# Two-layer transformer with neighbourhood, latent and differential attention and gated FFNs

A Trainium2 kernel in Tile, and a series of changes to it. Each change is traced through the code, then its result is given.

The activations `x` stay in SBUF as eight transposed tiles of 640 token columns, and each layer runs `ffn`, `attention` and `ffn` over them with `Boundary` norms between. `Stream` loads weight slabs by DMA from the sync queue into two `raw` slots and splits each half into a high and a low float32r tile, from which `mm3` makes three accumulating matmuls per product. Scores, products and transposes go through four one-bank `p` tiles and two two-bank `s2` tiles of PSUM, which fill its eight banks; the scalar and vector engines evacuate them, and GpSimd works on SBUF only. `BG` mixes the matmuls of the conditioning chunks into this work, and `fills` holds projections that are issued between attention heads. Nearly all working tiles share the 72 slots of tag `t`, and Tile derives the waits from each tile's writers and readers.

## The inputs

The reference program's inputs, by name, type and shape:

~~~text
x_prompt: float32 [1, 128, 1024]
x_sample: float32 [1, 512, 1024]
cache_mla_ckv: float32 [1, 2, 128, 128]
cache_mla_krope: float32 [1, 2, 128, 32]
cache_diff_k: float32 [1, 2, 4, 128, 64]
cache_diff_v: float32 [1, 2, 4, 128, 64]
cache_nat_k: float32 [1, 2, 8, 128, 64]
cache_nat_v: float32 [1, 2, 8, 128, 64]
c: float32 [1, 1024]
c_ctx: float32 [1024]
w_ada: float32 [2, 1024, 9216]
b_ada: float32 [2, 9216]
ffn1_norm: float32 [2, 1024]
ffn1_w_gate: float32 [2, 1024, 2816]
ffn1_w_up: float32 [2, 1024, 2816]
ffn1_w_down: float32 [2, 2816, 1024]
mix_norm: float32 [2, 1024]
w_in: float32 [2, 1024, 2720]
mla_q_norm: float32 [2, 256]
mla_w_uq: float32 [2, 256, 384]
mla_kv_norm: float32 [2, 128]
mla_w_ukv: float32 [2, 128, 512]
diff_lambda_q1: float32 [2, 32]
diff_lambda_k1: float32 [2, 32]
diff_lambda_q2: float32 [2, 32]
diff_lambda_k2: float32 [2, 32]
diff_subln: float32 [2, 64]
nat_rpb: float32 [2, 8, 15, 31]
w_out: float32 [2, 1024, 1024]
ffn2_norm: float32 [2, 1024]
ffn2_w_gate: float32 [2, 1024, 2816]
ffn2_w_up: float32 [2, 1024, 2816]
ffn2_w_down: float32 [2, 2816, 1024]
final_norm: float32 [1024]
~~~

## The kernel

This version passes the check below. Parts that the changes do not touch are left out, as marked.

~~~python
import math
import numpy as np
import concourse.bass as bass
import concourse.tile as tile
from concourse import mybir
F32 = mybir.dt.float32
F32R = mybir.dt.float32r
AF = mybir.ActivationFunctionType
ALU = mybir.AluOpType
AX = mybir.AxisListType
PSUM = bass.MemoryType.PSUM
L = 2
D = 1024
ND = 8
FF = 2816
NF = FF // 128
TOK = 640
S = 512
A0, A1 = 0, 384
B0, B1 = 384, 640
GR = ((A0, A1), (B0, B1))
PARTS = (((0, 384, 0),), ((384, 512, 0), (512, 640, 1)))
HALF = 640
SLAB = 2 * HALF
CHUNKS = ((0, 8), (8, 16), (16, 22))
EPS = 1e-6
MLA_SCALE = 96 ** -0.5
DIFF_SCALE = 32 ** -0.5
NAT_SCALE = 0.125
C_CQ, C_DQ, C_DK, C_DV, C_NQ, C_NK, C_NV = 0, 416, 672, 928, 1184, 1696, 2208
LA = {"ffn": 4, "attn": 1}
def ffn_segments(l, w):
    segs = []
    def gu(f, p):
        for k in range(ND):
            segs.append(((l, w, p, f, k), 128, (w + ("g" if p == "G" else "u"), l, k * 128, f * 128)))
    def down(c):
        for d in range(ND):
            for f in range(*CHUNKS[c]):
                segs.append(((l, w, "D", f, d), 128, (w + "d", l, f * 128, d * 128)))
    for f in range(NF):
        gu(f, "G")
        if f == 8:
            down(0)
        if f == 16:
            down(1)
        gu(f, "U")
    down(2)
    return segs
def attn_segments(l):
    segs = []
    def cols(tag, c0, width):
        for k in range(ND):
            segs.append(((l, tag, k), width, ("w_in", l, k * 128, c0)))
    cols("t1", C_CQ, 416)
    cols("nv0", C_NV, 256)
# ... lines 57 to 94 left out
def build(tc, I, O):
# ... lines 96 to 99 left out
    pc = es.enter_context(tc.tile_pool(name="pc", bufs=1))
    pu = es.enter_context(tc.tile_pool(name="pu", bufs=1))
    pp = es.enter_context(tc.tile_pool(name="pp", bufs=1, space=PSUM))
    es.enter_context(tc.manual_schedule())
    cnt = [0]
    def nm(s):
        cnt[0] += 1
        return f"{s}_{cnt[0]}"
    NT = 72
    def T(n=TOK, dt=F32):
        return pu.tile([128, n], dt, tag="t", name=nm("t"), bufs=NT)
    def HL(n=TOK):
        return T(n, F32R), T(n, F32R)
    def SM(n=16):
        return pu.tile([128, n], F32, tag="sm", name=nm("sm"), bufs=16)
    def P1(shape=(512,), dt=F32):
        return pp.tile([128] + list(shape), dt, tag="p", name=nm("p"), bufs=4)
    def P2(shape=(2, 512)):
        return pp.tile([128] + list(shape), F32, tag="s2", name=nm("s2"), bufs=2)
    V, A, G, PE = nc.vector, nc.scalar, nc.gpsimd, nc.tensor
    f32 = lambda ap: ap.bitcast(F32)
    def const(name, shape, dt=F32):
        return pc.tile([128] + shape, dt, name=name)
    c2 = const("c2", [ND, 2])
    nc.sync.dma_start(c2, I["c2"])
    vec = const("vec", [72])
    nc.sync.dma_start(vec, I["vec"])
    ident = const("ident", [128])
    nc.sync.dma_start(ident, I["ident"])
    x = [T() for d in range(ND)]
    for d in range(ND):
        nc.sync.dma_start(x[d], I["xT"][d])
    bada = const("bada", [L, 9, ND, 2])
    G.dma_start(bada, I["bada"])
    lamv = const("lamv", [L, 4, 32])
    G.dma_start(lamv, I["lamv"])
    krt = const("krt", [2, 4, 32])
    G.dma_start(krt, I["krt"])
    blk = const("blk", [2])
    G.dma_start(blk, I["blk"])
    ones = const("ones", [128])
    G.memset(ones, 1.0)
    mhalf = const("mhalf", [16])
    G.memset(mhalf, -0.5)
    ind = const("ind", [2, 2])
    G.memset(ind, 0.0)
    G.memset(ind[:, 0, 0:1], 1.0)
    G.memset(ind[:, 1, 1:2], 1.0)
    indr = const("indr", [2, 2], F32R)
    A.copy(indr, ind)
    adav = [const(f"adav{l}", [9, ND, 2]) for l in range(L)]
    neglam = const("neglam", [L])
    subg = const("subg", [L])
    vbase = lambda l: 24 * 0 + 30 * l
    gain = {("f1", l): vec[:, 30 * l:30 * l + 8] for l in range(L)}
    for l in range(L):
        gain["mix", l] = vec[:, 30 * l + 8:30 * l + 16]
        gain["f2", l] = vec[:, 30 * l + 16:30 * l + 24]
    qn = lambda l, c: vec[:, 30 * l + 24 + c:30 * l + 25 + c]
    kvn = lambda l: vec[:, 30 * l + 26:30 * l + 27]
    sub = lambda l: vec[:, 30 * l + 27:30 * l + 28]
    fin = vec[:, 60:68]
    A.activation(c2, c2, AF.Silu)
    class Stream:
        def __init__(self):
            self.raw, self.hl = {}, {}
            self.nd = self.ns = 0
            self.la = LA["ffn"]
        def dma_to(self, p):
            while self.nd <= min(p, (len(used) - 1) // 2):
                t = pu.tile([128, SLAB], F32, tag="raw", name=nm("raw"), bufs=2)
                i = 2 * self.nd
                n = HALF + used[i + 1] if i + 1 < len(used) else used[i]
                nc.sync.dma_start(t[:, :n], I["W"][self.nd, :, :n])
                self.raw[self.nd] = t
                self.nd += 1
        def split_to(self, s):
            while self.ns <= min(s, len(used) - 1):
                i = self.ns
                self.dma_to(i // 2 + (i % 2))
                o, n = HALF * (i % 2), used[i]
                r = self.raw[i // 2][:, o:o + n]
                h, lo = HL()
                A.copy(h[:, :n], r)
                V.tensor_tensor(lo[:, :n], r, f32(h[:, :n]), ALU.subtract)
                self.hl[i] = (h, lo)
                self.ns += 1
        def get(self, key):
            s, o, w = pos[key]
            self.split_to(s + self.la)
            h, lo = self.hl[s]
            return h[:, o:o + w], lo[:, o:o + w]
    W = Stream()
    def mm3(out, a, b, start, stop):
        PE.matmul(out, a[0], b[0], start=start, stop=False)
        PE.matmul(out, a[0], b[1], start=False, stop=False)
        PE.matmul(out, a[1], b[0], start=False, stop=stop)
    ada_raw = {}
    def ada_load(l, c, k):
        if (l, c, k) not in ada_raw:
            t = T(512)
            nc.sync.dma_start(t, I["ADA"][l, c, k])
            ada_raw[l, c, k] = t
# ... lines 203 to 246 left out
    def ada_chunk_pe(l, c):
        ps = P1()
        for k in range(ND):
            t = ada_raw.pop((l, c, k))
            PE.matmul(ps[0:2, :], c2[:, k, :], t, start=(k == 0), stop=(k == ND - 1))
            yield
        yield from ada_rows(l, c, ps)
    class Background:
        def __init__(self):
            self.todo = [(0, c) for c in range(4, 18)] + [(1, c) for c in range(18)]
            self.cur = None
            self.done = set()
            self.limit = (0, 17)
        def step(self, n=1):
            for _ in range(n):
                if self.cur is None:
                    if not self.todo:
                        return
                    if self.todo[0] > self.limit:
                        return
                    key = self.todo.pop(0)
                    self.cur = (key, ada_chunk(*key, ahead=self.todo[0] if key != self.limit and self.todo else None))
                try:
                    next(self.cur[1])
                except StopIteration:
                    self.done.add(self.cur[0])
                    self.cur = None
        def finish(self):
            while self.cur is not None:
                self.step()
        def require(self, l, c):
            if (l, c) <= (0, 1):
                return
            while (l, 2 * c + 1) not in self.done:
                self.step()
    BG = Background()
    class Norm:
        def __init__(self, g):
            self.g = g
            self.c0, self.c1 = GR[g]
            self.n = self.c1 - self.c0
            self.acc = None
        def sq(self, d):
            t = T(self.n)
            A.activation(t, x[d][:, self.c0:self.c1], AF.Square)
            if self.acc is None:
                self.acc = t
            else:
                V.tensor_tensor(self.acc, self.acc, t, ALU.add)
        def stats(self):
            nt = self.n // 128
            ps = P1((nt, 2))
            for j in range(nt):
                PE.matmul(ps[:, j, :], self.acc[:, j * 128:(j + 1) * 128], ones[:, 0:2], start=True, stop=True)
            rs = SM(nt)
            V.tensor_scalar(rs, ps[:, :, 0], 1.0 / D, EPS, ALU.mult, ALU.add)
            G.tensor_tensor(rs, rs, mhalf[:, 0:nt], ALU.pow)
            self.dg = T(self.n)
            for j in range(nt):
                V.tensor_scalar(self.dg[:, j * 128:(j + 1) * 128], ident, rs[:, j:j + 1], None, ALU.mult)
        def bcast(self):
            self.bc = P1((self.n,))
            PE.matmul(self.bc, ones, self.dg, start=True, stop=True)
        def apply(self, d, hT, sc, sh):
            xn = T(self.n)
            V.tensor_tensor(xn, self.bc, x[d][:, self.c0:self.c1], ALU.mult)
            y = T(self.n)
            for a, b, v in PARTS[self.g]:
                A.activation(y[:, a - self.c0:b - self.c0], xn[:, a - self.c0:b - self.c0], AF.Identity,
                             bias=sh[:, d, v:v + 1], scale=sc[:, d, v:v + 1])
            h = hT[d][0][:, self.c0:self.c1]
            A.copy(h, y)
            V.tensor_tensor(hT[d][1][:, self.c0:self.c1], y, f32(h), ALU.subtract)
        def final(self, d):
            xn = T(self.n)
            V.tensor_tensor(xn, self.bc, x[d][:, self.c0:self.c1], ALU.mult)
            y = T(self.n)
            A.activation(y, xn, AF.Identity, scale=fin[:, d:d + 1])
            G.dma_start(O["yT"][d][:, self.c0:self.c1], y)
    class Boundary:
        def __init__(self, l, w):
            self.l, self.w = l, w
            self.na, self.nb = Norm(0), Norm(1)
            self.hT = {}
        def ap(self, n, d):
            if self.w == "final":
                n.final(d)
                return
            if d not in self.hT:
                self.hT[d] = HL()
            i = ("f1", "mix", "f2").index(self.w)
            BG.require(self.l, 3 * i + 1)
            n.apply(d, self.hT, adav[self.l][:, 3 * i + 1], adav[self.l][:, 3 * i])
        def under_b(self, d):
            n = self.na
            if d == 0:
                n.stats()
            elif d == 2:
                n.bcast()
            elif d >= 3:
                lo, hi = ((0, 2), (2, 4), (4, 6), (6, 8))[d - 3] if d < 7 else (8, 8)
                for e in range(lo, hi):
                    self.ap(n, e)
        def hooks(self):
            def second():
                self.nb.bcast()
                for d in range(ND):
                    self.ap(self.nb, d)
            return [self.nb.stats, second]
    def update(d, g, ps, gate):
        for a, b, v in PARTS[g]:
            V.scalar_tensor_tensor(x[d][:, a:b], ps[:, a - GR[g][0]:b - GR[g][0]], gate[:, d, v:v + 1],
                                   x[d][:, a:b], ALU.mult, ALU.add)
    def hcols(hT, k, c0, c1):
        return hT[k][0][:, c0:c1], hT[k][1][:, c0:c1]
    def ffn(l, w, bound, nbound, rate):
        W.la = LA['ffn']
        hT = bound.hT
# ... lines 365 to 367 left out
        def gu(f, p, g, ps):
            for k in range(ND):
                mm3(ps, W.get((l, w, p, f, k)), hcols(hT, k, *GR[g]), k == 0, k == ND - 1)
        sil = {}
        def silu(f, g, ps):
            if f not in sil:
                sil[f] = T()
            A.activation(sil[f][:, GR[g][0]:GR[g][1]], ps, AF.Silu)
        def post(f, g, ps):
            c0, c1 = GR[g]
            if f not in aT:
                aT[f] = HL()
            a = sil[f][:, c0:c1]
            V.tensor_tensor(a, ps, a, ALU.mult)
            A.copy(aT[f][0][:, c0:c1], a)
            V.tensor_tensor(aT[f][1][:, c0:c1], a, f32(aT[f][0][:, c0:c1]), ALU.subtract)
        def hook():
            if hooks:
                hooks.pop(0)()
        def down_mm(d, g, c):
            ps = P1((GR[g][1] - GR[g][0],))
            f0, f1 = CHUNKS[c]
            for f in range(f0, f1):
                mm3(ps, W.get((l, w, "D", f, d)), hcols(aT, f, *GR[g]),
                    f == f0, f == f1 - 1)
            update(d, g, ps, gate)
        def down(c):
            for d in range(ND):
                for g in range(2):
                    down_mm(d, g, c)
                BG.step(rate)
            for f in range(*CHUNKS[c]):
                del aT[f]
# ... lines 401 to 445 left out
    def attention(l, bound, nbound):
        W.la = LA['attn']
        hT = bound.hT
        hooks = bound.hooks()
        def hook():
            if hooks:
                hooks.pop(0)()
        nkc, nvc = T(512), T(512)
        nc.sync.dma_start(nkc, I["nctx"][l, 0])
        nc.sync.dma_start(nvc, I["nctx"][l, 1])
        def feat(tag, g):
            ps = P1((GR[g][1] - GR[g][0],))
            for k in range(ND):
                mm3(ps, W.get((l, tag, k)), hcols(hT, k, *GR[g]), k == 0, k == ND - 1)
            return ps
        def tokmm(tag, c0, width, k0=0):
            ps = P1((width,))
            for k in range(ND):
                wh, wl = W.get((l, tag, k))
                hh, hl = hcols(hT, k, c0, c0 + 128)
                PE.matmul(ps, hh, wh, start=(k == 0), stop=False)
                PE.matmul(ps, hl, wh, start=False, stop=False)
                PE.matmul(ps, hh, wl, start=False, stop=(k == ND - 1))
            return ps
        def split(h, lo, src, scale=None):
            if scale is None:
                A.copy(h, src)
                V.tensor_tensor(lo, src, f32(h), ALU.subtract)
            else:
                A.activation(h, src, AF.Copy, scale=scale)
                V.scalar_tensor_tensor(lo, src, scale, f32(h), ALU.mult, ALU.subtract)
        def vsplit(src):
            t = pu.tile([128, 4, 2, 64], F32R, tag="t", name=nm("v"), bufs=NT)
            split(t[:, :, 0], t[:, :, 1], src.rearrange("p (h d) -> p h d", h=4))
            return t
        def PQ(dt=F32):
            return pu.tile([128, 128], dt, tag="pqk", name=nm("pqk"), bufs=12)
        fills = []
        def fill(n=1):
            for _ in range(n):
                if fills:
                    fills.pop(0)[1]()
        def require(name):
            while any(f[0] == name for f in fills):
                fill()
        def soft(parts, scale, nt):
            mx, sm = SM(nt), SM(nt)
            for i, (ps, out, ax) in enumerate(parts):
                V.tensor_reduce(mx[:, i:i + 1], ps, ax, ALU.max)
            nmx = SM(nt)
            V.tensor_scalar(nmx, mx, -scale, None, ALU.mult)
            for i, (ps, out, ax) in enumerate(parts):
                A.activation(out, ps, AF.Exp, bias=nmx[:, i:i + 1], scale=scale, accum_out=sm[:, i:i + 1])
            return sm
        def recip(sm, nt):
            rc = SM(nt)
            V.reciprocal(rc, sm)
            return rc
        vN = {}
        vPn = T(512)
        Qn, Kn, QPn, KPn = {}, {}, {}, {}
        oT = {}
        of = {}
        def nv_tile(hf, j):
            ps = tokmm(f"nv{hf}", j * 128, 256)
            if j < 4:
                vN[hf, j] = vsplit(ps)
            else:
                A.copy(vPn[:, hf * 256:(hf + 1) * 256], ps)
                vN[hf, 4] = vsplit(nvc[:, hf * 256:(hf + 1) * 256])
                if hf == 1:
                    G.dma_start(O["nv"][l], vPn)
        def nq(i, g):
            ps = feat(f"nq{i}", g)
            if g == 0:
                Qn[i] = HL(S)
                split(Qn[i][0][:, 0:384], Qn[i][1][:, 0:384], ps, NAT_SCALE)
            else:
                split(Qn[i][0][:, 384:512], Qn[i][1][:, 384:512], ps[:, 0:128], NAT_SCALE)
                QPn[i] = PQ()
                A.activation(QPn[i], ps[:, 128:256], AF.Copy, scale=NAT_SCALE)
        def nk(i, g):
            ps = feat(f"nk{i}", g)
            if g == 0:
                K = Kn[i] = HL()
                split(K[0][:, 0:256], K[1][:, 0:256], ps[:, 0:256])
                split(K[0][:, 384:512], K[1][:, 384:512], ps[:, 256:384])
                split(K[0][:, 256:384], K[1][:, 256:384], nkc[:, i * 128:(i + 1) * 128])
            else:
                K = Kn[i]
                split(K[0][:, 512:640], K[1][:, 512:640], ps[:, 0:128])
                KPn[i] = PQ()
                A.copy(KPn[i], ps[:, 128:256])
                G.dma_start(O["nkT"][l, i], KPn[i])
        bias = {}
        def load_bias(h):
            bias[h] = T(), T(512)
            nc.sync.dma_start(bias[h][0], I["nbias"][l, h, :, 0:640])
            nc.sync.dma_start(bias[h][1], I["nbias"][l, h, :, 640:1152])
        def krange(K, part, rows, cb):
            k = K[part][rows[0]:rows[1]]
            if cb == 0:
                return k[:, 0:384]
            if cb == 1:
                return k[:, 0:512]
            if cb == 2:
                return k[:, 128:640].rearrange("p (b a k) -> p a b k", a=2, b=2)
            return k[:, 256:640]
        NK = (384, 512, 512, 384)
        BR = ((0, 0, 384), (1, 0, 512), (1, 0, 512), (0, 256, 640))
        KT = {4: ((0, 2), (1, 2), (2, 2), (3, 0)), 0: ((0, 0), (1, 0)), 1: ((0, 1), (1, 1), (2, 0)),
              2: ((1, 3), (2, 1), (3, 1)), 3: ((2, 3), (3, 2))}
        QR = {4: (0, 512), 0: (0, 256), 1: (0, 384), 2: (128, 512), 3: (256, 512)}
# ... lines 559 to 583 left out
        def nat_norm(h):
            st = nat[h]
            rc = recip(st["sm"], 4)
            for cb in range(4):
                t = st["P"][cb]
                G.tensor_scalar(t, t, rc[:, cb:cb + 1], 1.0, ALU.mult, ALU.mult)
        def nat_T(h):
# ... lines 591 to 594 left out
            for grp in ((1,), (4,), (0, 3), (2,)):
                ps = P1()
                o = 0
                for kt in grp:
                    st["PT"][kt] = (hl, c0) = place[kt]
                    o0 = o
                    for cb, p in KT[kt]:
                        PE.transpose(ps[:, o:o + 128], st["P"][cb][:, p * 128:(p + 1) * 128], ident)
                        o += 128
                    split(hl[0][:, c0:c0 + o - o0], hl[1][:, c0:c0 + o - o0], ps[:, o0:o])
        def nat_PV(h):
            i, hd = h // 2, h % 2
            st = nat.pop(h)
            ps = P1()
            order = (4, 1, 0, 3, 2)
            for n, kt in enumerate(order):
                pt, o = st["PT"][kt]
                q0, q1 = QR[kt]
                lhs = vN[h // 4, kt][:, h % 4].rearrange("p a d -> p (a d)")
                for part in range(2):
                    PE.matmul(ps[:, q0:q1], lhs, pt[part][:, o:o + q1 - q0],
                              start=(n + part == 0), stop=(n == 4 and part == 1), skip_group_check=True)
            if ("n", i) not in of:
                of["n", i] = T()
            tb = T(512)
            A.copy(tb[0:64], ps[64:128])
            V.tensor_tensor(of["n", i][64 * hd:64 * hd + 64, 0:512], ps[0:64], tb[0:64], ALU.add)
        def prompt(maps, scale, vs, lam=None):
            n = len(maps)
            ps = [P1((128,)) for i in range(n)]
            mx, sm = SM(n), SM(n)
            for i, (q, k) in enumerate(maps):
                PE.matmul(ps[i], q, k, start=True, stop=True)
                V.tensor_reduce(mx[:, i:i + 1], ps[i], AX.X, ALU.max)
            nmx = SM(n)
            V.tensor_scalar(nmx, mx, -scale, None, ALU.mult)
            t = T()[:, :n * 128].rearrange("p (a k) -> p a k", a=n)
            for i in range(n):
                A.activation(t[:, i], ps[i], AF.Exp, bias=nmx[:, i:i + 1], scale=scale, accum_out=sm[:, i:i + 1])
            yield
            rc = recip(sm, n)
            if lam is None:
                pl = [t[:, i] for i in range(n)]
                for i in range(n):
                    G.tensor_scalar(pl[i], pl[i], rc[:, i:i + 1], 1.0, ALU.mult, ALU.mult)
            else:
                pl = []
                for i in range(0, n, 2):
                    r2 = SM(1)
                    V.tensor_scalar(r2, rc[:, i + 1:i + 2], lam, None, ALU.mult)
                    G.tensor_scalar(t[:, i], t[:, i], rc[:, i:i + 1], 1.0, ALU.mult, ALU.mult)
                    V.scalar_tensor_tensor(t[:, i], t[:, i + 1], r2, t[:, i], ALU.mult, ALU.add)
                    pl.append(t[:, i])
            yield
            pt = P1((2, 128))
            for i in range(2):
                PE.transpose(pt[:, i], pl[i], ident)
            pts = T()[:, :256].rearrange("p (a k) -> p a k", a=2)
            A.copy(pts, pt)
            yield
            po = P1((2, 128))
            for i in range(2):
                PE.matmul(po[0:64, i], vs[i], pts[:, i], start=True, stop=True)
            self_o = yield
            for i in range(2):
                A.copy(self_o[64 * i:64 * i + 64, 512:640], po[0:64, i])
        def run_prompt(gen, o):
            steps = [lambda: next(gen), lambda: next(gen), lambda: next(gen)]
            def last():
                next(gen)
                try:
                    gen.send(o)
                except StopIteration:
                    pass
            return steps + [last]
        def finish_o(key, k):
            o = of.pop(key)
            oT[k] = HL()
            split(oT[k][0], oT[k][1], o)
        cqT = {}
        kr = None
        md = None
        M = {}
        def t1_mm(j):
            if j == 0:
                M["kr"] = pu.tile([128, 5, 32], F32, tag="kr", name=nm("kr"), bufs=1)
                M["ck"], M["ckP"] = HL(), (PQ(F32R), PQ(F32R))
                M["mc"] = T(256)
                nc.sync.dma_start(M["mc"], I["mctx"][l])
                cqT[0], cqT[1] = HL(), HL()
            ps = tokmm("t1", j * 128, 416)
            st = SM(2)
            junk = T()
            A.activation(junk[:, 0:256], ps[:, 0:256], AF.Square, scale=1.0 / 16, accum_out=st[:, 0:1])
            A.activation(junk[:, 256:384], ps[:, 256:384], AF.Square, scale=128 ** -0.5, accum_out=st[:, 1:2])
            A.copy(M["kr"][:, j], ps[:, 384:416])
            if j == 4:
                G.dma_start(O["kr"][l], M["kr"][:, 4])
            rs = SM(2)
            G.tensor_scalar(rs, st, EPS, 1.0, ALU.add, ALU.mult)
            G.tensor_tensor(rs, rs, mhalf[:, 0:2], ALU.pow)
            t = M["t", j] = T()
            V.tensor_scalar(t[:, 0:256], ps[:, 0:256], rs[:, 0:1], None, ALU.mult)
            V.tensor_scalar(t[:, 256:384], ps[:, 256:384], rs[:, 1:2], None, ALU.mult)
        def t1_post(j):
            t = M.pop(("t", j))
            ps = P1((3, 128))
            for c in range(3):
                PE.transpose(ps[:, c], t[:, c * 128:(c + 1) * 128], ident)
            ck = M["ck"]
            kd = hcols(M, "ck", 128 + j * 128, 256 + j * 128) if j < 4 else M["ckP"]
            dsts = [hcols(cqT, 0, j * 128, (j + 1) * 128), hcols(cqT, 1, j * 128, (j + 1) * 128), kd]
            for c, (h, lo) in enumerate(dsts):
                g = qn(l, c) if c < 2 else kvn(l)
                A.activation(h, ps[:, c], AF.Identity, scale=g)
                V.scalar_tensor_tensor(lo, ps[:, c], g, f32(h), ALU.mult, ALU.subtract)
            if j == 4:
                o = T(128)
                V.tensor_scalar(o, ps[:, 2], kvn(l), None, ALU.mult)
                G.dma_start(O["ckvT"][l], o)
                split(ck[0][:, 0:128], ck[1][:, 0:128], M["mc"][:, 0:128])
        def kr_post():
            kr = M.pop("kr")
            src = kr[:, 0:4].rearrange("p j (b h e) -> p (j b) h e", b=2, h=2)
            t1, t2 = T(128), T(128)
            G.tensor_tensor(t1, kr[:, 0:4].rearrange("p j d -> p (j d)"), krt[:, 0].rearrange("p j d -> p (j d)"), ALU.mult)
            t2v = t2.rearrange("p (b h e) -> p b h e", b=8, h=2)
            sn = krt[:, 1].rearrange("p j (b h e) -> p (j b) h e", b=2, h=2)
            for a in range(2):
                G.tensor_tensor(t2v[:, :, a], src[:, :, 1 - a], sn[:, :, a], ALU.mult)
            G.tensor_tensor(t1, t1, t2, ALU.add)
            M["krt"] = (t1, kr)
        def kr_T():
            t1, kr = M.pop("krt")
            ps, ps2 = P1(), P1((128,))
            for j in range(4):
                PE.transpose(ps[0:32, j * 128:(j + 1) * 128], t1[:, j * 32:(j + 1) * 32], ident)
            PE.transpose(ps2[0:32, :], kr[:, 4], ident)
            u = M["krT"] = HL()
            split(u[0][0:32, 128:640], u[1][0:32, 128:640], ps[0:32])
            split(u[0][0:32, 0:128], u[1][0:32, 0:128], M["mc"][0:32, 128:256])
            M["krP"] = PQ()
            A.copy(M["krP"][0:32], ps2[0:32])
        for j in range(3):
            t1_mm(j)
            hook()
        while hooks:
            hook()
        for j in range(3):
            t1_post(j)
        for j in (3, 4):
            t1_mm(j)
        load_bias(0)
        for j in range(5):
            nv_tile(0, j)
            if j == 1:
                t1_post(3)
                kr_post()
            if j == 2:
                t1_post(4)
            if j == 3:
                kr_T()
        for fn in (nq, nk):
            for g in range(2):
                fn(0, g)
        def add_fill(name, fn, *a):
            fills.append((name, lambda: fn(*a)))
        for i in (1, 2, 3):
            if i == 2:
                for j in range(5):
                    add_fill("nv1", nv_tile, 1, j)
            for fn in (nq, nk):
                for g in range(2):
                    add_fill(f"qk{i}", fn, i, g)
        def pv_pair_prompt(i):
            r = lambda t, hd: t[64 * hd:64 * hd + 64]
            gen = prompt([(r(QPn[i], hd), r(KPn[i], hd)) for hd in range(2)], 1.0,
                         [vPn[:, (2 * i + hd) * 64:(2 * i + hd + 1) * 64] for hd in range(2)])
            return run_prompt(gen, of["n", i])
        nat_scores(0)
        ptodo = []
        for h in range(8):
            i = h // 2
            load_bias(h + 1) if h < 7 else None
            nat_norm(h)
            if h < 7:
                if h % 2 == 1:
                    require(f"qk{(h + 1) // 2}")
                nat_scores(h + 1)
            if ptodo:
# ... lines 785 to 810 left out
        def wo(ks, d, g):
            ps = P1((GR[g][1] - GR[g][0],))
            for n, k in enumerate(ks):
                mm3(ps, W.get((l, "wo", k, d)), hcols(oT, k, *GR[g]), n == 0, n == len(ks) - 1)
            update(d, g, ps, g2)
        NATK = (4, 5, 6, 7)
# ... lines 817 to 826 left out
        ROWS = ((0, 96), (0, 128))
        NOPE = ((0, 64), (64, 128))
        ROPE = ((64, 96), (32, 64))
        SW = [(i + 8 if i % 16 < 8 else i - 8) for i in range(32)]
        def rope(xf):
            sw, t = T(512), T(512)
            V.stream_shuffle(sw, xf[:, 0:512], SW)
            V.tensor_tensor(t, xf[:, 0:512], cs[0], ALU.mult)
            G.tensor_tensor(sw, sw, cs[1], ALU.mult)
            V.tensor_tensor(t, t, sw, ALU.add)
            return t
        def uq_mm(m, g):
            ps = P1((GR[g][1] - GR[g][0],))
            for k in range(2):
                mm3(ps, W.get((l, "uq", k, m)), hcols(cqT, k, *GR[g]), k == 0, k == 1)
            return ps
        def uq_rope():
            xf = T()
            for g in range(2):
                ps = uq_mm(2, g)
                A.copy(xf[:, GR[g][0]:GR[g][1]], ps)
            y = rope(xf)
            u = M["qrT"] = HL(S)
            split(u[0], u[1], y)
            qp = M["qrP"] = PQ()
            A.copy(qp, xf[:, 512:640])
# ... lines 853 to 891 left out
        def mla_v():
            M["vP"] = pu.tile([128, 256], F32, tag="vp", name=nm("vp"), bufs=2)
# ... lines 894 to 914 left out
        def PT_PV(P, vs, h, okey, qp):
# ... lines 916 to 942 left out
            return tr, pv
        def pview(t):
            return t.rearrange("p (a k) -> p a k", a=2)
        class MlaUnit:
            def __init__(self, h, qp):
                self.h, self.qp = h, qp
# ... lines 949 to 966 left out
            def norm(self):
                rc = recip(self.sm, 2)
                for q in range(2):
                    G.tensor_scalar(self.P[q], self.P[q], rc[:, q:q + 1], 1.0, ALU.mult, ALU.mult)
                self.T, self.PV = PT_PV(self.P, vM, self.h, ("m", self.h // 2), self.qp)
        Qd, Kd, vD, QPd, KPd = {}, {}, {}, {}, {}
        def dv_tile(j):
            ps = tokmm("dv", j * 128, 256)
            if j < 4:
                vD[j + 1] = vsplit(ps)
            else:
                M["vPd"] = pu.tile([128, 256], F32, tag="vp", name=nm("vp"), bufs=2)
                A.copy(M["vPd"], ps)
                G.dma_start(O["dv"][l], M["vPd"])
                vD[0] = vsplit(M["dc"][:, 256:512])
# ... lines 982 to 1002 left out
        class DiffUnit:
            def __init__(self, h, qp):
                self.h, self.qp = h, qp
            def scores(self):
                h, t, hd = self.h, self.h // 2, self.h % 2
                self.P, self.P2, self.sm = [], [], SM(4)
                for q in range(2):
                    c = slice((2 * self.qp + q) * 128, (2 * self.qp + q + 1) * 128)
                    for m in range(2):
# ... lines 1012 to 1022 left out
                        i = 2 * m + q
                        A.activation(pview(o), ps[:, :, 0:320], AF.Exp, bias=nmx, scale=DIFF_SCALE,
                                     accum_out=self.sm[:, i:i + 1])
                        (self.P, self.P2)[m].append(o)
            def norm(self):
                rc = recip(self.sm, 4)
                r2 = SM(2)
                V.tensor_scalar(r2, rc[:, 2:4], neglam[:, l:l + 1], None, ALU.mult)
                for q in range(2):
                    G.tensor_scalar(self.P[q], self.P[q], rc[:, q:q + 1], 1.0, ALU.mult, ALU.mult)
                    V.scalar_tensor_tensor(self.P[q], self.P2[q], r2[:, q:q + 1], self.P[q], ALU.mult, ALU.add)
                self.P2 = None
                self.T, self.PV = PT_PV(self.P, vD, self.h, ("d", self.h // 2), self.qp)
        def mla_prompt(t):
            rows = lambda h: slice(*ROWS[h % 2])
            gen = prompt([(QPm[h][rows(h)], KPm[h][rows(h)]) for h in (2 * t, 2 * t + 1)], MLA_SCALE,
                         [M["vP"][:, h * 64:(h + 1) * 64] for h in (2 * t, 2 * t + 1)])
            return run_prompt(gen, of["m", t])
        def diff_prompt(t):
            gen = prompt([(QPd[t][32 * i:32 * i + 32], KPd[t][32 * i:32 * i + 32]) for i in range(4)], DIFF_SCALE,
                         [M["vPd"][:, h * 64:(h + 1) * 64] for h in (2 * t, 2 * t + 1)], neglam[:, l:l + 1])
            return run_prompt(gen, of["d", t])
        def finish_diff(t):
            o = of.pop(("d", t))
            sq = T()
            A.activation(sq, o, AF.Square)
            ps = P1((5, 2))
            for j in range(5):
                PE.matmul(ps[:, j], sq[:, j * 128:(j + 1) * 128], blk, start=True, stop=True)
            rs = SM(10)
            V.tensor_scalar(rs, ps.rearrange("p a b -> p (a b)"), EPS, None, ALU.add)
            G.tensor_tensor(rs, rs, mhalf[:, 0:10], ALU.pow)
            e = T()
            V.tensor_copy(e.rearrange("p (a d) -> p a d", a=10), rs.unsqueeze(2).to_broadcast([128, 10, 64]))
            ps = P2((1024,))
            for j in range(5):
                PE.transpose(ps[:, j * 128:(j + 1) * 128], e[:, j * 128:(j + 1) * 128], ident)
            rs = ps[:, 0:TOK]
            y = T()
            V.scalar_tensor_tensor(y, o, subg[:, l:l + 1], rs, ALU.mult, ALU.mult)
            oT[2 + t] = HL()
            split(oT[2 + t][0], oT[2 + t][1], y)
        for t in range(2):
            for tag in ("dq", "dk"):
                for g in range(2):
                    add_fill(f"d{t}", dqk, tag, t, g)
        for j in range(5):
            add_fill("dv", dv_tile, j)
        units = [MlaUnit(h, qp) for h in range(4) for qp in range(2)]
        units += [DiffUnit(h, qp) for h in range(4) for qp in range(2)]
        nfill = (2, 2, 1, 1, 1, 1, 1, 1) + (1,) * 8
        units[0].scores()
        ptodo, pdone = [], None
        for n, u in enumerate(units):
            u.norm()
            if n + 1 < 16:
# ... lines 1079 to 1130 left out
    for l in range(L):
        li = 0.8 - 0.6 * math.exp(-0.3 * l)
        pr = SM(2)
        tt = T(64).rearrange("p (a k) -> p a k", a=2)
        lv = lamv[:, l].rearrange("p (a b) k -> p a b k", a=2)
        V.tensor_tensor(tt, lv[:, :, 0], lv[:, :, 1], ALU.mult)
        V.tensor_reduce(pr, tt, AX.X, ALU.add)
        A.activation(pr, pr, AF.Exp)
        V.tensor_tensor(neglam[:, l:l + 1], pr[:, 1:2], pr[:, 0:1], ALU.subtract)
        V.tensor_scalar(neglam[:, l:l + 1], neglam[:, l:l + 1], -li, None, ALU.add)
        V.tensor_scalar(subg[:, l:l + 1], sub(l), 1.0 - li, None, ALU.mult)
    b.na.bcast()
    b.hooks0 = True
    for d in range(ND):
        b.ap(b.na, d)
    b.nb.bcast()
    for d in range(ND):
        b.ap(b.nb, d)
    b.hooks = lambda: []
    for l in range(L):
        b2 = Boundary(l, "mix")
        BG.limit = (l, 17)
        ffn(l, "f1", b, b2, 4)
        BG.finish()
        b3 = Boundary(l, "f2")
        attention(l, b2, b3)
        b = Boundary(l + 1, "f1") if l + 1 < L else Boundary(l, "final")
        BG.limit = (l + 1, 7)
        ffn(l, "f2", b3, b, 2)
    b.nb.stats()
    b.nb.bcast()
    for d in range(ND):
        b.nb.final(d)
    es.close()
def rope_tables():
    half = 8
    freqs = np.float32(10000.0) ** (-np.arange(half, dtype=np.float32) / np.float32(half))
    t = np.arange(S)
    c, r = t // 8, t % 8
    cos = np.zeros((32, S), np.float32)
    sin = np.zeros((32, S), np.float32)
    for d in range(32):
        p = (r if d < 16 else c).astype(np.float32)
        ang = p * freqs[d % 8]
        cos[d] = np.cos(ang)
        sin[d] = np.sin(ang) * (-1.0 if d % 16 < 8 else 1.0)
    return cos, sin
def bias_index():
    idx = np.zeros((128, 9, 128), np.int64)
    MASK, ZERO = 15 * 31, 15 * 31 + 1
# ... lines 1181 to 1195 left out
def layout(inp):
# ... lines 1197 to 1210 left out
    W = np.zeros(((len(used) + 1) // 2, 128, SLAB), np.float32)
# ... lines 1212 to 1217 left out
    a["c2"] = np.stack([f["c"][0], f["c_ctx"]], -1).reshape(ND, 128, 2).transpose(1, 0, 2)
    col = lambda v: v.reshape(-1, 128).T
    vec = np.zeros((128, 72), np.float32)
    for l in range(L):
        b = 30 * l
        vec[:, b:b + 8] = col(f["ffn1_norm"][l])
        vec[:, b + 8:b + 16] = col(f["mix_norm"][l])
        vec[:, b + 16:b + 24] = col(f["ffn2_norm"][l])
        vec[:, b + 24:b + 26] = col(f["mla_q_norm"][l])
        vec[:, b + 26:b + 27] = col(f["mla_kv_norm"][l])
        vec[:, b + 27:b + 28] = np.concatenate([f["diff_subln"][l], f["diff_subln"][l]])[:, None]
    vec[:, 60:68] = col(f["final_norm"])
    a["vec"] = vec
    lam = np.stack([f["diff_lambda_q1"], f["diff_lambda_k1"], f["diff_lambda_q2"], f["diff_lambda_k2"]], 1)
    a["lamv"] = np.broadcast_to(lam[None], (128, L, 4, 32))
    a["ident"] = np.eye(128, dtype=np.float32)
    a["blk"] = np.kron(np.eye(2), np.full((64, 1), 1.0 / 64)).astype(np.float32)
    cos, sin = rope_tables()
    a["cs"] = np.stack([np.tile(cos, (4, 1)), np.tile(sin, (4, 1))])
    a["krt"] = np.stack([cos.T.reshape(4, 128, 32).transpose(1, 0, 2), sin.T.reshape(4, 128, 32).transpose(1, 0, 2)], 1)
    nk = f["cache_nat_k"][0].transpose(0, 1, 3, 2).reshape(L, 4, 128, 128).transpose(0, 2, 1, 3).reshape(L, 128, 512)
    nv = f["cache_nat_v"][0].transpose(0, 2, 1, 3).reshape(L, 128, 512)
    a["nctx"] = np.stack([nk, nv], 1)
    dk = f["cache_diff_k"][0].transpose(0, 1, 3, 2).reshape(L, 2, 128, 128).transpose(0, 2, 1, 3).reshape(L, 128, 256)
    dv = f["cache_diff_v"][0].transpose(0, 2, 1, 3).reshape(L, 128, 256)
    ckv = f["cache_mla_ckv"][0].transpose(0, 2, 1)
    kr = np.zeros((L, 128, 128), np.float32)
    kr[:, 0:32] = f["cache_mla_krope"][0].transpose(0, 2, 1)
    a["dctx"] = np.concatenate([dk, dv], 2)
    a["mctx"] = np.concatenate([ckv, kr], 2)
    rp = np.concatenate([f["nat_rpb"].reshape(L, 8, 15 * 31), np.full((L, 8, 1), -1e30, np.float32),
                         np.zeros((L, 8, 1), np.float32)], 2)
    a["nbias"] = rp[:, :, bias_index()]
    return {k: np.ascontiguousarray(v) for k, v in a.items()}
OUTS = {"yT": (ND, 128, TOK), "ckvT": (L, 128, 128), "kr": (L, 128, 32), "dkT": (L, 2, 128, 128),
        "dv": (L, 128, 256), "nkT": (L, 4, 128, 128), "nv": (L, 128, 512)}
def unlayout(o):
    y = o["yT"].reshape(D, TOK).T
    ys = y[:S].reshape(64, 8, D).transpose(1, 0, 2).reshape(1, S, D)
    yp = y[S:].reshape(1, 128, D)
    ckv = o["ckvT"].transpose(0, 2, 1)[None]
    heads = lambda t, n: t.reshape(L, n, 64, 128).transpose(0, 1, 3, 2)[None]
    toks = lambda t, n: t.reshape(L, 128, n, 64).transpose(0, 2, 1, 3)[None]
    return (yp, ys, ckv, o["kr"][None], heads(o["dkT"], 4), toks(o["dv"], 4), heads(o["nkT"], 8), toks(o["nv"], 8))
def kernel(**inputs):
    import concourse.bacc as bacc
    from concourse.bass_utils import run_bass_kernel_spmd
    arrays = layout(inputs)
    nc = bacc.Bacc("TRN2", target_bir_lowering=False, num_devices=1)
    I = {k: nc.dram_tensor(f"in_{k}", v.shape, mybir.dt.from_np(v.dtype), kind="ExternalInput").ap()
         for k, v in arrays.items()}
    O = {k: nc.dram_tensor(f"out_{k}", s, F32, kind="ExternalOutput").ap() for k, s in OUTS.items()}
    with tile.TileContext(nc) as tc:
        build(tc, I, O)
    r = run_bass_kernel_spmd(nc, [{f"in_{k}": v for k, v in arrays.items()}], core_ids=[0])
    return tuple(np.ascontiguousarray(t) for t in unlayout({k: r.results[0][f"out_{k}"] for k in OUTS}))
~~~

## The check

Each version is built for the chip and then run in the instruction-level simulator with its race detector on. The run must end, and the outputs must be finite and agree with the reference within bounds. A version can fail by a data race (a PSUM bank conflict among them), a semaphore race, a deadlock, NaN or inf, wrong values, a read of memory that it has not written, or a refusal by the build. The simulator fills memory that was never written with NaN and refuses most reads of bytes that still belong to an earlier tile. Tile gives a tile its slot at its first write; tiles of one tag take their slots in the order in which the code first writes them, while other ready work may be reordered; a deadlock over slots is found when the kernel is built.

## Change 1, to the kernel above

~~~diff
--- before.py
+++ after.py
@@ -135,7 +135,7 @@
     G.dma_start(lamv, I["lamv"])
     krt = const("krt", [2, 4, 32])
     G.dma_start(krt, I["krt"])
-    blk = const("blk", [2])
+    blk = const("blk", [128])
     G.dma_start(blk, I["blk"])
     ones = const("ones", [128])
     G.memset(ones, 1.0)
@@ -147,6 +147,8 @@
     G.memset(ind[:, 1, 1:2], 1.0)
     indr = const("indr", [2, 2], F32R)
     A.copy(indr, ind)
+    epsb = const("epsb", [1])
+    G.memset(epsb, EPS)
     adav = [const(f"adav{l}", [9, ND, 2]) for l in range(L)]
     neglam = const("neglam", [L])
     subg = const("subg", [L])
@@ -1046,18 +1048,12 @@
             o = of.pop(("d", t))
             sq = T()
             A.activation(sq, o, AF.Square)
-            ps = P1((5, 2))
-            for j in range(5):
-                PE.matmul(ps[:, j], sq[:, j * 128:(j + 1) * 128], blk, start=True, stop=True)
-            rs = SM(10)
-            V.tensor_scalar(rs, ps.rearrange("p a b -> p (a b)"), EPS, None, ALU.add)
-            G.tensor_tensor(rs, rs, mhalf[:, 0:10], ALU.pow)
-            e = T()
-            V.tensor_copy(e.rearrange("p (a d) -> p a d", a=10), rs.unsqueeze(2).to_broadcast([128, 10, 64]))
-            ps = P2((1024,))
-            for j in range(5):
-                PE.transpose(ps[:, j * 128:(j + 1) * 128], e[:, j * 128:(j + 1) * 128], ident)
-            rs = ps[:, 0:TOK]
+            ps = P2()
+            for hf in range(2):
+                PE.matmul(ps[:, hf, 0:320], blk, sq[:, hf * 320:(hf + 1) * 320], start=True, stop=True)
+            rs = T()
+            A.activation(pview(rs), ps[:, :, 0:320], AF.Identity, bias=epsb)
+            G.tensor_tensor(rs, rs, mhalf[:, 0:1].to_broadcast([128, TOK]), ALU.pow)
             y = T()
             V.scalar_tensor_tensor(y, o, subg[:, l:l + 1], rs, ALU.mult, ALU.mult)
             oT[2 + t] = HL()
@@ -1231,7 +1227,7 @@
     lam = np.stack([f["diff_lambda_q1"], f["diff_lambda_k1"], f["diff_lambda_q2"], f["diff_lambda_k2"]], 1)
     a["lamv"] = np.broadcast_to(lam[None], (128, L, 4, 32))
     a["ident"] = np.eye(128, dtype=np.float32)
-    a["blk"] = np.kron(np.eye(2), np.full((64, 1), 1.0 / 64)).astype(np.float32)
+    a["blk"] = np.kron(np.eye(2), np.full((64, 64), 1.0 / 64)).astype(np.float32)
     cos, sin = rope_tables()
     a["cs"] = np.stack([np.tile(cos, (4, 1)), np.tile(sin, (4, 1))])
     a["krt"] = np.stack([cos.T.reshape(4, 128, 32).transpose(1, 0, 2), sin.T.reshape(4, 128, 32).transpose(1, 0, 2)], 1)
~~~

The change makes `blk` a 128 by 128 block-averaging matrix, so `finish_diff` gets its group means by two matmuls into a `P2` tile, then adds `epsb` and applies the power in SBUF, without transposes. Two things are to be checked: whether each column of `blk` averages exactly the 64 rows of its own partition's group, and whether the two 320-column halves of `ps` land in `rs` in token order.

`np.kron(np.eye(2), np.full((64, 64), 1.0 / 64))` holds 1/64 where row and column lie in the same 64-row half and zero elsewhere. `PE.matmul(ps[:, hf, 0:320], blk, sq[:, hf * 320:(hf + 1) * 320], start=True, stop=True)` forms `blk.T @ sq` over 128 partitions. Output partition m therefore receives 1/64 of the sum of the 64 squares in its own half, so every partition holds its own group's mean for each token.

`P2()` is `(2, 512)` in fp32, two banks. Half 0 fills columns 0 to 319 of the first bank and half 1 the same columns of the second, each by one complete matmul. `pview(rs)` cuts 640 columns into two runs of 320, so `ps[:, 0, k]` becomes token k and `ps[:, 1, k]` token 320 + k, matching the slices of `sq`. `A.activation` adds `epsb`, which `G.memset` filled with `EPS`. The power then runs on `G` over `rs`, an SBUF tile, and `V.scalar_tensor_tensor` multiplies `o` by the same columns, so the normalisation is unchanged in value.

Verdict: it passes the check.

Result: the version passed the check.

## Change 2, on top of change 1

~~~diff
--- before.py
+++ after.py
@@ -139,7 +139,7 @@
     G.dma_start(blk, I["blk"])
     ones = const("ones", [128])
     G.memset(ones, 1.0)
-    mhalf = const("mhalf", [16])
+    mhalf = const("mhalf", [8])
     G.memset(mhalf, -0.5)
     ind = const("ind", [2, 2])
     G.memset(ind, 0.0)
@@ -623,16 +623,16 @@
             V.tensor_tensor(of["n", i][64 * hd:64 * hd + 64, 0:512], ps[0:64], tb[0:64], ALU.add)
         def prompt(maps, scale, vs, lam=None):
             n = len(maps)
-            ps = [P1((128,)) for i in range(n)]
+            ps = P1((n, 128))
+            for i, (q, k) in enumerate(maps):
+                PE.matmul(ps[:, i], q, k, start=True, stop=True)
             mx, sm = SM(n), SM(n)
-            for i, (q, k) in enumerate(maps):
-                PE.matmul(ps[i], q, k, start=True, stop=True)
-                V.tensor_reduce(mx[:, i:i + 1], ps[i], AX.X, ALU.max)
+            V.tensor_reduce(mx, ps, AX.X, ALU.max)
             nmx = SM(n)
             V.tensor_scalar(nmx, mx, -scale, None, ALU.mult)
             t = T()[:, :n * 128].rearrange("p (a k) -> p a k", a=n)
             for i in range(n):
-                A.activation(t[:, i], ps[i], AF.Exp, bias=nmx[:, i:i + 1], scale=scale, accum_out=sm[:, i:i + 1])
+                A.activation(t[:, i], ps[:, i], AF.Exp, bias=nmx[:, i:i + 1], scale=scale, accum_out=sm[:, i:i + 1])
             yield
             rc = recip(sm, n)
             if lam is None:
~~~

The change shortens `mhalf` to eight columns and lets `prompt` write all its score maps into one `P1` tile, reduced by a single `tensor_reduce`. Two things are to be checked: whether the matmuls from different start partitions can share the one bank of `ps` without harming each other's columns, and whether every read of `mhalf` stays within eight columns.

`pv_pair_prompt` builds its two maps with `r = lambda t, hd: t[64 * hd:64 * hd + 64]`, so the operands of the first matmul start at partition 0 and those of the second at partition 64. Each contracts over 64 rows, which places them in two row tiles of the array. Both outputs cover 128 partitions, and `ps = P1((n, 128))` puts them at columns 0 to 127 and 128 to 255 of one bank.

The loop issues the two matmuls back to back on `PE`; the first reader, `V.tensor_reduce(mx, ps, AX.X, ALU.max)`, comes after both, so nothing between them makes `PE` wait. The TensorE page of the Trainium skill says that matmuls in different row tiles run concurrently, and its PSUM page that two such writes to one bank and quadrant collide, a rule that names the bank and not the columns. `diff_prompt`, with four row starts, has the same fault but is reached later in `attention`.

The reads of `mhalf` are `0:nt` with `nt` 3 or 2, `0:2` and `0:1`, all inside eight columns. The score matmuls race in their bank.

Verdict: it fails with a data race.

Result: the version failed with a data race.

~~~text
PsumBankConflict: PSUM bank conflict (core 0): PE WRITE(p_1111_6674) and the earlier PE WRITE(p_1111_6674) both use PSUM bank 2, partitions 0-31, and nothing orders them: the earlier instruction is PE instruction #3931 and engine PE is only synchronized with PE instructions through #3884. PSUM collision: two Tensor Engine matmuls from different row tiles (stationary operands at SBUF partitions 0 and 64, tiling mode 64x128) write the same PSUM bank quadrant (partitions 0-127 and 0-127) without ordering. The PE array runs different row tiles of one tiling mode concurrently; on trn2 this is NRT error 1004 (PSUM_COLLISION) at 4 or more fp32 columns per matmul and silently wrong sums at 1-2 columns. Order the two with a semaphore wait, or put them on different banks. (neuron-cc's scheduler fences such pairs, in a pass concourse does not run; Tile serializes the accesses to each PSUM bank.)
[cut]
~~~

## Change 3, to the kernel above

~~~diff
--- before.py
+++ after.py
@@ -621,16 +621,16 @@
             V.tensor_tensor(of["n", i][64 * hd:64 * hd + 64, 0:512], ps[0:64], tb[0:64], ALU.add)
         def prompt(maps, scale, vs, lam=None):
             n = len(maps)
-            ps = [P1((128,)) for i in range(n)]
+            ps = P1((n, 128))
+            for i, (q, k) in enumerate(maps):
+                PE.matmul(ps[:, i], q, k, start=True, stop=True)
             mx, sm = SM(n), SM(n)
-            for i, (q, k) in enumerate(maps):
-                PE.matmul(ps[i], q, k, start=True, stop=True)
-                V.tensor_reduce(mx[:, i:i + 1], ps[i], AX.X, ALU.max)
+            V.tensor_reduce(mx, ps, AX.X, ALU.max)
             nmx = SM(n)
             V.tensor_scalar(nmx, mx, -scale, None, ALU.mult)
             t = T()[:, :n * 128].rearrange("p (a k) -> p a k", a=n)
             for i in range(n):
-                A.activation(t[:, i], ps[i], AF.Exp, bias=nmx[:, i:i + 1], scale=scale, accum_out=sm[:, i:i + 1])
+                A.activation(t[:, i], ps[:, i], AF.Exp, bias=nmx[:, i:i + 1], scale=scale, accum_out=sm[:, i:i + 1])
             yield
             rc = recip(sm, n)
             if lam is None:
~~~

The change replaces the separate PSUM tiles of `prompt` by one `P1` tile of `n` blocks and takes all row maxima with one `tensor_reduce`. Two things are to be checked: whether `tensor_reduce` over `AX.X` yields one maximum per block in the matching column of `mx`, and whether matmuls with operands at different start partitions can write the same bank of `ps` and leave each block intact.

`ps = P1((n, 128))` has the free shape n by 128, and `mx` is `SM(n)`. A reduction over `AX.X` folds the innermost axis, just as `V.tensor_reduce(pr, tt, AX.X, ALU.add)` folds a two-by-32 view into two columns. Column i of `mx` therefore gets the maximum of block i, and `nmx[:, i:i + 1]` matches `ps[:, i]` in the `Exp`. This place holds.

`pv_pair_prompt` slices its operands as `t[64 * hd:64 * hd + 64]`, so the two matmuls contract over partitions 0 to 63 and 64 to 127, two different row tiles. Both write all 128 partitions, at columns 0 to 127 and 128 to 255 of the single bank of `ps`. They are adjacent on `PE`, and the reduction that reads `ps` follows both, so no wait separates them.

The PSUM page of the Trainium skill states that row tiles may not write one bank and quadrant together and that software must order them; program order on `PE` lets the two overlap. `diff_prompt` repeats the fault with four row starts, but its units run after the eight heads. The first pair already collides.

Verdict: it fails with a data race.

Result: the version failed with a data race.

~~~text
PsumBankConflict: PSUM bank conflict (core 0): PE WRITE(p_1111_6672) and the earlier PE WRITE(p_1111_6672) both use PSUM bank 2, partitions 0-31, and nothing orders them: the earlier instruction is PE instruction #3931 and engine PE is only synchronized with PE instructions through #3884. PSUM collision: two Tensor Engine matmuls from different row tiles (stationary operands at SBUF partitions 0 and 64, tiling mode 64x128) write the same PSUM bank quadrant (partitions 0-127 and 0-127) without ordering. The PE array runs different row tiles of one tiling mode concurrently; on trn2 this is NRT error 1004 (PSUM_COLLISION) at 4 or more fp32 columns per matmul and silently wrong sums at 1-2 columns. Order the two with a semaphore wait, or put them on different banks. (neuron-cc's scheduler fences such pairs, in a pass concourse does not run; Tile serializes the accesses to each PSUM bank.)
[cut]
~~~
